# A change to a kernel

A Trainium2 kernel in Tile. Each change is traced through the code before it is run; then its result is given, and at the end why.

## The inputs

From the reference program:

~~~python
D_MODEL = 1024
BATCH = 1
SEQ = 1024
DEPTH = 1
DEC_BATCH = 1
DEC_SEQ = 64
PAST_LEN = 512
CHUNK = 64
Q_BLOCK = 128
NORM_EPS = 1e-6
SSM_D_INNER = 2 * D_MODEL
SSM_HEAD_DIM = 64
SSM_HEADS = SSM_D_INNER // SSM_HEAD_DIM
SSM_GROUPS = 4
SSM_HEADS_PER_GROUP = SSM_HEADS // SSM_GROUPS
SSM_D_STATE = 128
SSM_CONV = 4
SSM_CONV_DIM = SSM_D_INNER + 2 * SSM_GROUPS * SSM_D_STATE
DT_MIN = 1e-3
DT_MAX = 1e-1
ATT_HEADS = 8
ATT_HEAD_DIM = 64
ATT_QK_WIDTH = 2 * ATT_HEADS * ATT_HEAD_DIM
ATT_V_WIDTH = ATT_HEADS * 2 * ATT_HEAD_DIM
ROPE_THETA = 500000.0
ROT_DIM = ATT_HEAD_DIM // 4
D_FF = 2816
FFN_CONV = 3
IN_SIZES = (SSM_D_INNER, SSM_CONV_DIM, SSM_HEADS, ATT_QK_WIDTH, ATT_QK_WIDTH, ATT_V_WIDTH, D_MODEL, D_MODEL)
IN_WIDTH = sum(IN_SIZES)
kernel_name = "hybrid_ssd_diffattn_convffn_stream_step"
~~~

The reference program's inputs, by name, type and shape:

~~~text
x_prompt: float32 [1, 1024, 1024]
x_sample: float32 [1, 64, 1024]
cache_k: float32 [1, 1, 512, 16, 64]
cache_v: float32 [1, 1, 512, 8, 128]
state_ssm: float32 [1, 1, 32, 64, 128]
state_ssm_conv: float32 [1, 1, 3, 3072]
state_ffn_conv: float32 [1, 1, 2, 2816]
norm_mix_w: float32 [1, 1024]
w_in: float32 [1, 1024, 10272]
ssm_conv_w: float32 [1, 4, 3072]
ssm_conv_b: float32 [1, 3072]
ssm_dt_bias: float32 [1, 32]
ssm_a_log: float32 [1, 32]
ssm_d: float32 [1, 32]
ssm_norm_w: float32 [1, 2048]
q_norm_w: float32 [1, 64]
k_norm_w: float32 [1, 64]
lambda_q1: float32 [1, 64]
lambda_k1: float32 [1, 64]
lambda_q2: float32 [1, 64]
lambda_k2: float32 [1, 64]
subln_w: float32 [1, 128]
w_branch_ssm: float32 [1, 2048, 1024]
w_branch_attn: float32 [1, 1024, 1024]
w_out: float32 [1, 1024, 1024]
norm_ffn_w: float32 [1, 1024]
w_up: float32 [1, 1024, 5632]
ffn_conv_w: float32 [1, 3, 2816]
ffn_conv_b: float32 [1, 2816]
w_down: float32 [1, 2816, 1024]
~~~

## The kernel

This version passes the check below. Parts that the changes do not touch are left out, as marked.

~~~python
import math
from itertools import chain
from contextlib import ExitStack
import concourse.bass as bass
import concourse.tile as tile
from concourse import mybir
from concourse._compat import with_exitstack
F32 = mybir.dt.float32
R32 = mybir.dt.float32r
AF = mybir.ActivationFunctionType
ALU = mybir.AluOpType
AX = mybir.AxisListType
PSUM = bass.MemoryType.PSUM
DRAM = bass.MemoryType.DRAM
P = 128
D = 1024
KT = D // P
TP, TS = 1024, 64
T = TP + TS
PAST = 512
WIDE = ((0, 384), (384, 384), (768, 320))
HT = T // 2
W2, O2 = (272, 272), (0, 272)
CH = tuple((HT * c + O2[s], W2[s]) for c in range(2) for s in range(2))
UNIT = 363.0
EPS = 1e-6
LAMBDA_INIT = 0.8 - 0.6 * math.exp(0.0)
NEG = -1.0e30
DFF = 2816
FT = DFF // P
NORM = (128, 256, 192, 192, 192, 128)
LN_EXP = "natural_log_exp_and_others"
DOWN = (8, 8, 6)
ORD = (0, 1, 5, 2, 3, 4, 6)
QW = T // 4
ROWS = dict(fa=4, fb=4, fu=4, fs=2, fp=3, fh=2)
LANDING = 4
PARTS = ("b11", "t2", "b21", "t3", "t1", "t4", "b22")
FPADW = 2 + TP + 2 + TS
FCONVW = FPADW - 2
CONV_TILES = 24
B_Q, B_K, B_V, B_Z, B_X, B_G = 0, 8, 16, 20, 36, 60
WMAX = 4 * (256 + 16)
ATT_FIRST = (3, 0, 2, 1, 7, 5, 6, 4, 8)
ATT_ORDER = (3, 7, 0, 6, 1, 5, 2, 4, 8)
BG = 8
TURNS = ((0, 1), (2,), (3,), (4,), (5,), (6, 7))
SOON = 150
LEAD = 2
APART = 2
ROOTS = ((0, 1), (1, 3), (3, 6), (6, 9))
QUICK = 400
AT = 4
DEEP = 1
PROBS = 4
RAW = 6
IN_ROWS = dict(fa=4, fs=2, fu=2, fp=3, fc=3, fx=4, ss=2)
ZS = 4
AHEAD_IN = 100
AHEAD = 100
ZR = 3
LAST = 200
FIRST = 4
ATT_STEPS = 1.12
SCAN_STEPS = 1.03
BRANCH_AT = 1
def group(g):
    return 16 + g, 20 + g, *range(4 * g, 4 * g + 4)
ORDER = (("c", group(0)), ("g", (11, 10)), ("c", group(1)), ("g", (9, 8)), ("c", group(2)), ("c", group(3)))
INPUT = [(k, i) for k in "qk" for i in range(4)] + [("z", i) for i in range(8)] + [("g", i) for i in (1, 2, 3, 6, 7)]
Q_DONE = 3
O_MIX, O_FFN, O_CW, O_CB, O_SN, O_D = 0, 8, 16, 112, 136, 152
O_QN, O_KN, O_FW, O_FB, O_CS = 168, 176, 184, 250, 272
O_FS, O_DTB, O_AL, O_SUB, O_LAM = 344, 388, 420, 452, 580
N_PRM = 836
@with_exitstack
def hybrid_layer(ctx: ExitStack, tc: tile.TileContext, xT, xt, prm, cst, rope, wvd, win, wbs, wba, wout, wup, wdn,
                 ckT, cv, st0, yT, kT, v, ssm, conv, ffn):
    nc = tc.nc
    V, S, G, PE = nc.vector, nc.scalar, nc.gpsimd, nc.tensor
    act = S.activation
    load = nc.sync.dma_start
    send = nc.scalar.dma_start
    dram = ctx.enter_context(tc.tile_pool(name="dram", bufs=1, space=DRAM))
    cp = ctx.enter_context(tc.tile_pool(name="cp", bufs=1))
    def scratch(name, shape, dt=F32):
        return dram.tile(shape, dt, name=name, tag=name)
    q_st, k_st = (scratch(n, [2 * D, T]) for n in ("q_st", "k_st"))
    q_r, k_r = (scratch(n, [D, T]) for n in ("q_r", "k_r"))
    c_st = scratch("c_st", [2 * D, PAST])
    p_sc = {n: scratch(f"p_{n}", [4 * P, HT]) for n in ("t3", "t1", "t4", "b22", "b12")}
    m_sc, n_sc = scratch("m_sc", [D, T]), scratch("n_sc", [D, T])
    x_sc = scratch("x_sc", [3 * D, T])
    o_sc, y_sc = scratch("o_sc", [2 * D, T]), scratch("y_sc", [3 * D, T])
    z_sc, g_sc = scratch("z_sc", [2 * D, T]), scratch("g_sc", [2 * D, T])
    a_sc = scratch("a_sc", [9, 32, P])
    r_sc = scratch("r_sc", [9, P])
    h_sc = scratch("h_sc", [DFF, T])
    t_sc = scratch("t_sc", [DFF, T])
    par = cp.tile([P, N_PRM], F32, name="par")
    con = cp.tile([P, 4 * P], F32, name="con")
    ident, ones, tri, blk = (con[:, i * P : (i + 1) * P] for i in range(4))
    eps_t = cp.tile([P, 1], F32, name="eps_t")
    V.memset(eps_t, EPS)
    def col(o):
        return par[:, o : o + 1]
    pm = ctx.enter_context(tc.tile_pool(name="pm", bufs=2, space=PSUM))
    more, at_bank = (None, 0), 0
    def acc(w):
        nonlocal at_bank
        pool, n = more
        at_bank = (at_bank + 1) % (n + 2)
        pool, tag = (pool, "mx") if at_bank < n else (pm, "mm")
        t = pool.tile([P, 512], F32, name=tag, tag=tag)
        return t[:, :w]
    wp, wide = tc.alloc_tile_pool(name="wp0", bufs=1, side="right"), WMAX
    extra, turn, ahead, quick = None, 0, AHEAD_IN, QUICK
    def weight_tiles(k, m, pool=None):
        nonlocal turn
        if pool is None:
            turn = (turn + 1) % 3
        p, b = (pool, 1) if pool is not None else (extra, 1) if extra is not None and turn == 0 else (wp, 2)
        w = p.tile([P, wide], F32, name="w_f", tag="w_f", bufs=b)
        hi = p.tile([P, wide], R32, name="w_hi", tag="w_hi", bufs=b)
        lo = p.tile([P, wide], R32, name="w_lo", tag="w_lo", bufs=b)
        return [t[:, : k * m].rearrange("p (k m) -> p k m", k=k) for t in (w, hi, lo)]
    def weights(block, k, m, pool=None):
        w, hi, lo = weight_tiles(k, m, pool)
        with tc.high_priority(ahead):
            load(out=w, in_=block.rearrange("p (k m) -> p k m", k=k))
            S.copy(hi, w)
            V.tensor_tensor(out=lo, in0=w, in1=hi, op=ALU.subtract)
        return hi, lo
    seen = {}
    def after(*names):
        pins = ExitStack()
        for n in names:
            pins.enter_context(tc.issue_after(seen[n].ins))
        return pins
    def product(ps, terms):
        n = len(terms)
        for i, (a_hi, a_lo, b_hi, b_lo) in enumerate(terms):
            PE.matmul(ps, a_hi, b_hi, start=i == 0, stop=False)
            PE.matmul(ps, a_hi, b_lo, start=False, stop=False)
            PE.matmul(ps, a_lo, b_hi, start=False, stop=i == n - 1)
    def product_over(ps, w_hi, w_lo, rows_of):
        product(ps, [(w_hi[:, k], w_lo[:, k], *rows_of[k]) for k in range(KT)])
    def project(block, evac):
        w_hi, w_lo = weights(block, KT, P)
        for (c, w), rows_of in zip(CH, plain):
            ps = acc(w)
            product_over(ps, w_hi, w_lo, rows_of)
            with tc.high_priority(ahead):
                evac(ps, c, w)
            yield w
    def units_of(name, s, at=None):
        pool = un1 if (at or name)[0] == "b" else un2
        return [pool.tile([P, 4, W2[s]], R32, name=f"{name}{s}{x}", tag=f"{at or name}{s}{x}") for x in range(2)]
    def k_rows(parts, c, s):
        return [[t[:, k % 4] for t in parts[f"b{k // 4 + 1}{c + 1}", s]] for k in range(KT)]
    def branch(halves, side, src, wts, gates, adds, out):
        def next_to(m, c, w):
            tiles = []
            for d, r0 in ([(g_sc, gates)] if gates is not None else []) + [(d, 0) for d in adds]:
                t = side()[:, :w]
                load(out=t, in_=d[r0 + P * m : r0 + P * (m + 1), c : c + w])
                tiles.append(t)
            return tiles
# ... lines 169 to 206 left out
    def store(dst):
        return lambda m, c, t: load(out=dst[P * m : P * (m + 1), c : c + t.shape[1]], in_=t)
    def run(gen):
        for _ in gen:
            pass
    def rstd_of(pool, out, mean, w, tag, scale=1.0, top=384, t=None):
        t = t or [pool.tile([P, top], F32, name=f"{tag}{i}", tag=f"{tag}{i}") for i in range(2)]
        u, r = (x[: out.shape[0], :w] for x in t)
        act(u, mean, AF.Ln, bias=eps_t[: out.shape[0]], scale=scale)
        act(r, u, AF.Exp, scale=-0.5)
        seen["root"] = act(u, r, AF.Square, scale=math.sqrt(0.5 * scale))
        V.scalar_tensor_tensor(u, mean, EPS / scale, u, ALU.add, ALU.mult)
        V.scalar_tensor_tensor(out, u, -1.5, r, ALU.add, ALU.mult)
    dq = tc.alloc_tile_pool(name="dq", bufs=1)
    nacum, decs = (dq.tile([P, 9, 32], F32, name=n) for n in ("nacum", "decs"))
    dtt = dq.tile([P, 2, 9, 32], F32, name="dtt")
    dt_tok, dtw = dtt[:, 0], dtt[:, 1]
    conv_o = dq.tile([P, CONV_TILES, 6], F32, name="conv_o")
    xn_pool = tc.alloc_tile_pool(name="xn", bufs=1)
    xn = [[xn_pool.tile([P, KT, w], R32, name=f"xn_{u}{x}", tag=f"{u}{x}") for u in ("hi", "lo")] for x, (c, w) in enumerate(WIDE)]
    rr = tc.alloc_tile_pool(name="rr", bufs=1)
    rrow, rt = rr.tile([P, T], F32, name="rrow"), rr.tile([9, P], F32, name="rt")
    s1 = ExitStack()
    ps1 = None
    psv = tc.alloc_tile_pool(name="psv", bufs=6, space=PSUM)
    more = psv, 6
    def stat(w):
        t = ps1.tile([P, 512], F32, name="st", tag="st")
        return t[:, :w]
    nx = tc.alloc_tile_pool(name="nx", bufs=1, side="right")
    st = tc.alloc_tile_pool(name="st", bufs=1, side="right")
    extra = tc.alloc_tile_pool(name="wx1", bufs=1, side="right")
    first = tc.alloc_tile_pool(name="wx0", bufs=1, side="right")
    rtok = dq.tile([P, 9], F32, name="rtok")
# ... lines 241 to 245 left out
    def plain_rows():
        c = 0
        for x, w in enumerate(NORM):
            xc = nx.tile([P, KT, max(NORM)], F32, name="xc", tag="xc", bufs=4)
# ... lines 250 to 262 left out
    def token_roots():
        V.memset(rtok, 1.0)
        for a, b in ROOTS:
            for i in range(a, b):
                n = min(P, T - i * P)
                t = nx.tile([P, D], F32, name="xt", tag="xt", bufs=9)
                load(out=t[:n], in_=xt[P * i : P * i + n, :])
                act(t[:n], t[:n], AF.Square, accum_out=rtok[:n, i : i + 1])
            rstd_of(nx, rtok[:, a:b], rtok[:, a:b], b - a, "nt", 1.0 / D, 9)
            yield
    def staged(name):
        return st.tile([P, 384], F32, name=name, tag="zr", bufs=ZR)
    def values(f, w2, dt=None):
        m = 256 if dt is None else 272
        for i in range(9):
            n = min(P, T - i * P)
            ps = acc(m)[:n]
            hi, lo = (t[:, :, P * (i % 3) : P * (i % 3) + n] for t in xn[i // 3])
# ... lines 281 to 332 left out
    ps1 = s1.enter_context(tc.tile_pool(name="ps1", bufs=1, space=PSUM))
    more = s1.enter_context(tc.tile_pool(name="psx", bufs=5, space=PSUM)), 5
# ... lines 335 to 339 left out
    wp, wide = tc.alloc_tile_pool(name="wp", bufs=1, side="right"), 4 * 256
    extra = None
    un1 = tc.alloc_tile_pool(name="xq", bufs=1, side="right")
    st = tc.alloc_tile_pool(name="st", bufs=1, side="right")
    raw = tc.alloc_tile_pool(name="raw", bufs=1, side="right")
# ... lines 345 to 348 left out
    load(out=r_sc, in_=rt)
    load(out=rrow, in_=r_sc.rearrange("a b -> (a b)")[:T].unsqueeze(0).to_broadcast([P, T]))
    w2 = [weights(win[B_V + u], 4, 256) for u in range(2)]
    third = values(2, by_k(w2))
    places = units_of("b22", 0), units_of("b22", 1)
    w3 = []
    for u in range(2):
        w = wp.tile([P, wide], F32, name="w_f", tag="w_f", bufs=2)[:, :1024]
# ... lines 357 to 364 left out
    def split(hi, lo, src):
        S.copy(hi, src)
        V.tensor_tensor(out=lo, in0=src, in1=hi, op=ALU.subtract)
    def cols(s):
        return slice(O2[s], O2[s] + W2[s])
# ... lines 370 to 374 left out
    def raw_row(name):
        return raw.tile([P, T], F32, name=name, tag="raw", bufs=RAW)
# ... lines 377 to 384 left out
        def put(n, src):
            for s in range(2):
                split(*(y[:, k] for y in parts[n, s]), src[:, cols(s)])
        put("b11", b11)
        V.tensor_tensor(out=t1, in0=b12, in1=b11, op=ALU.subtract)
        put("b21", b21)
        yield
        V.tensor_tensor(out=t2, in0=b22, in1=t1, op=ALU.subtract)
        V.tensor_tensor(out=t3, in0=b22, in1=b12, op=ALU.subtract)
        V.tensor_tensor(out=t4, in0=b21, in1=t2, op=ALU.subtract)
# ... lines 395 to 402 left out
    wq8 = cp.tile([P, 8], F32, name="wq8")
# ... lines 404 to 409 left out
    un2 = tc.alloc_tile_pool(name="xd", bufs=1)
    rows_l = tc.alloc_tile_pool(name="rl", bufs=1)
    rows_r = tc.alloc_tile_pool(name="rg", bufs=1, side="right")
    def row(tag, name, dt=F32):
        if tag in ("fa", "fs", "fu"):
            w = {"fa": KT * P, "fs": 4 * P, "fu": HT}[tag]
            return rows_l.tile([P, w], dt, name=name, tag=tag, bufs=IN_ROWS[tag])
        w = {"ss": T}.get(tag, HT)
        return rows_r.tile([P, w], dt, name=name, tag=tag, bufs=IN_ROWS[tag])
    def couple(t, n=2):
        return t[:, : n * QW].rearrange("p (a t) -> p a t", a=n)
    def left_parts(blocks, early=None, by=G, order=(0, 1, 2, 3)):
        a = []
        for src in blocks:
            w = wp.tile([P, wide], F32, name="w_f", tag="w_f", bufs=2)
# ... lines 425 to 431 left out
        def own(src):
            t = row("fa", "wh", R32)
            hi, lo = t[:, :n], t[:, 4 * P : 4 * P + n]
            split(hi, lo, src)
            return hi, lo
        def shared():
            t = [wp.tile([P, wide], R32, name=x, tag=x, bufs=2) for x in ("w_hi", "w_lo")]
            for i, src in enumerate((s1, q22)):
                hi, lo = (x[:, 512 * i : 512 * i + n] for x in t)
                split(hi, lo, src)
                yield 4 + i, (hi, lo)
# ... lines 443 to 456 left out
        hi, lo = (wp.tile([P, wide], R32, name=x, tag=x, bufs=2)[:, :n] for x in ("w_hi", "w_lo"))
        split(hi, lo, s2)
        yield 6, (hi, lo)
    def more_left(f):
        x = next(coming, None)
        if x is not None:
            left.setdefault(f, {})[x[0]] = x[1]
    made, quarter = {}, {}
    def quarter_places():
        for names in (("q11", "q21"), ("q22", "q12")):
            w = wp.tile([P, wide], F32, name="w_f", tag="w_f", bufs=2)
            for i, q in enumerate(names):
                quarter[q] = w[:, 512 * i : 512 * (i + 1)]
    def make_left(x, what, blocks):
# ... lines 471 to 501 left out
        elif what == 6:
            hi, lo = (wp.tile([P, wide], R32, name=y, tag=y, bufs=2)[:, :n] for y in ("w_hi", "w_lo"))
        else:
            if len(made[x]) == 7:
                made[x].append([wp.tile([P, wide], R32, name=y, tag=y, bufs=2) for y in ("w_hi", "w_lo")])
# ... lines 507 to 528 left out
    FIRST_BLOCK = dict(q=B_Q, k=B_K, z=B_Z, g=B_G)
    LATER = {1: "t1", 3: "t4", 4: "b22"}
    squares, begun_squares = {}, set()
    def blocks_of(n):
        kind, j = INPUT[n]
        return [win[FIRST_BLOCK[kind] + 2 * j + r] for r in range(2)]
    def plain_left(n):
        hi, lo = weights(blocks_of(n)[0], KT, P)
        return [t.rearrange("p k m -> p (k m)") for t in (hi, lo)]
    def in_parts(n, early=None):
        return left_parts(blocks_of(n), early, V if n < 2 else G)
    def load_part(n, at=None):
        for s in range(2):
            hi, lo = parts[n, s] = units_of(n, s, at)
            seen["part"] = load(out=lo.bitcast(F32), in_=p_sc[n].rearrange("(k p) t -> p k t", p=P)[:, :, cols(s)])
    def split_part(n, *behind):
        with ExitStack() as pins:
            for x in behind:
                pins.enter_context(tc.issue_after(x.ins))
            for s in range(2):
                hi, lo = parts[n, s]
                split(hi, lo, lo.bitcast(F32))
    ripe = []
    def in_pair(n):
        kind, j = INPUT[n]
        u1, u2 = row("fx" if n == 1 else "fu", "u1"), row("fu", "u2")
        banks, out = {}, {}
        def pile(key, p, s, start):
            if start:
                banks[key, s] = acc(W2[s])
            ps, w, b = banks[key, s], left[n][p], parts[PARTS[p], s]
            for k in range(4):
                c = slice(P * k, P * (k + 1))
                for i, (x, y) in enumerate(((0, 0), (0, 1), (1, 0))):
                    seen["mm"] = PE.matmul(ps, w[x][:, c], b[y][:, k], start=start and k == i == 0, stop=k == 3 and i == 2,
                                           skip_group_check=not start)
            return ps
        def to(r, c, s):
            if (r, c) not in out:
                out[r, c] = row("fp", "pre")
            a, w = O2[s], W2[s]
            return out[r, c][:, a : a + w]
# ... lines 571 to 613 left out
    def steps():
# ... lines 615 to 617 left out
        act(e, u, AF.Abs)
        act(e, e, AF.Exp, scale=-1.0)
        V.tensor_scalar_add(t, e, 2.0)
        V.reciprocal(t, t)
        V.tensor_tensor(out=t, in0=t, in1=e, op=ALU.mult)
        V.tensor_tensor(out=t2, in0=t, in1=t, op=ALU.mult)
# ... lines 624 to 629 left out
        V.tensor_scalar_max(u, u, 0.0)
        V.scalar_tensor_tensor(dt_tok, e, 2.0, u, ALU.mult, ALU.add)
        an = four[:, 864:896]
        act(an, par[:, O_AL : O_AL + 32], AF.Exp)
        V.scalar_tensor_tensor(da, dt_tok, -1.0, an.unsqueeze(1).to_broadcast([P, 9, 32]), ALU.mult, ALU.mult)
        V.memset(da[TS:, 8, :], 0.0)
        yield
        flat = lambda x: x.rearrange("p a b -> p (a b)")
        pa = stat(288)
        with tc.issue_after(seen["mm"].ins):
            PE.matmul(pa, tri, flat(da), start=True, stop=True)
        V.tensor_scalar(flat(nacum), pa, -1.0, None, ALU.mult)
        yield
        pl = stat(288)
        with tc.issue_after(seen["mm"].ins):
            PE.matmul(pl, ones, flat(da), start=True, stop=True)
        act(flat(decs), pl, AF.Exp)
        V.tensor_tensor(out=flat(dtw), in0=pl, in1=flat(nacum), op=ALU.add)
        act(dtw, dtw, AF.Exp)
        V.tensor_tensor(out=dtw, in0=dtw, in1=dt_tok, op=ALU.mult)
        V.tensor_scalar_max(dt_tok, dt_tok, 1e-37)
        act(dt_tok, dt_tok, AF.Ln)
        V.tensor_tensor(out=nacum, in0=nacum, in1=dt_tok, op=ALU.add)
        yield
        for c, w in WIDE:
            af = row("fc", "af")[:32, :w]
            pf = stat(512)
            with tc.issue_after(seen["mm"].ins):
                for i in range(c // P, -(-(c + w) // P)):
                    n = min(P, T - i * P)
                    PE.matmul(pf[:32, i * P - c : i * P - c + n], da[:n, i], tri[:n, :n], start=True, stop=True)
            V.tensor_copy(af, pf[:32, :w])
            m = (min(c + w, TP) - c) // P
            load(out=a_sc[c // P : c // P + m].rearrange("c h t -> h c t"), in_=af[:, : P * m].rearrange("h (c t) -> h c t", t=P))
            if c + w > TP:
                load(out=a_sc[8, :, :TS], in_=af[:, P * m : P * m + TS])
            yield
    def one_by_one(gen):
        while True:
            with after("copy", "read"):
                if next(gen, 0) == 0:
                    return
            yield 2
# ... lines 673 to 712 left out
    def finishing(kind):
# ... lines 714 to 732 left out
        def rows_at(y, r0, j, n, c, w):
            return y[r0 + P * j : r0 + P * (j + n), c : c + w].rearrange("(j p) t -> p j t", p=P)
        def part(j, c):
            def fetch():
                x = row("fx", "x")
                G.dma_start(out=x, in_=d[P * j : P * (j + 1), c : c + HT])
                return x
            def scale(x):
                V.scalar_tensor_tensor(x, x, wcol(j), rs[:, c : c + HT], ALU.mult, ALU.mult)
                return x.unsqueeze(1)
            at = j, 1, c, HT
            return job(fetch, scale, lambda: row("fc", "xh", R32)[:, :HT].unsqueeze(1), rows_at(to, 0, *at), rows_at(to, D, *at),
                       *(() if keep is None else (rows_at(keep, 0, *at), lambda: row("fc", "xl")[:, :HT].unsqueeze(1))))
        def turned(c):
            t = None
            def fetch():
                x, cosine = couple(row("fx", "x")), couple(row("fc", "rp"))
                G.dma_start(out=x, in_=d[0 : 2 * P, c : c + QW].rearrange("(j p) t -> p j t", p=P))
                G.dma_start(out=cosine, in_=rope[:, :, c : c + QW])
                return x, cosine
            def scale(both):
                nonlocal t
                x, cosine = both
                for j in range(2):
                    V.scalar_tensor_tensor(x[:, j], x[:, j], wcol(j), rs[:, c : c + QW], ALU.mult, ALU.mult)
                co, si = (cosine[:, i].unsqueeze(1).to_broadcast([P, 2, QW]) for i in range(2))
                t = row("fc", "rt")
                y = couple(t)
# ... lines 761 to 775 left out
    def cached_keys():
        def part(j):
            def fetch():
                x = row("fx", "x")[:, :PAST]
                G.dma_start(out=x, in_=ckT[P * j : P * (j + 1), :])
                return x
            return job(fetch, None, lambda: row("fc", "xh", R32)[:, :PAST], *(c_st[D * u + P * j : D * u + P * (j + 1), :] for u in range(2)))
        for j in range(KT):
            yield part(j)
    def begun_in(n):
        u = in_pair(n)
        next(u)
        return u
# ... lines 789 to 821 left out
    beside = chain(cached_keys(), one_by_one(steps()))
    for n in range(1, len(INPUT)):
        blocks = blocks_of(n + 1) if n + 1 < len(INPUT) else None
        u = pairs[1] if n == 1 else begun_in(n)
        for at, (p, s) in enumerate(rest if n == 1 else [(p, s) for p in range(7) for s in range(2)]):
# ... lines 827 to 833 left out
            take_turn(at)
            if n + 1 == len(INPUT) and at == 3:
                load_part("b12")
            elif n + 1 == len(INPUT) and at == 9:
                split_part("b12", seen["copy"], seen["read"])
        del left[n]
# ... lines 840 to 849 left out
    st = tc.alloc_tile_pool(name="st", bufs=1, side="right")
    cv_pool = tc.alloc_tile_pool(name="cv", bufs=1, side="right")
    s1.close()
    more = None, 0
    def gate_tiles(tiles):
        for j in tiles:
            def evac(ps, c, w):
                gt = staged("gt")[:, :w]
                if j < KT:
                    S.copy(gt, ps)
                else:
                    seen["tanh"] = act(gt, ps, AF.Tanh, scale=0.5)
                seen["stored"] = load(out=g_sc[P * j : P * (j + 1), c : c + w], in_=gt)
            yield from project(win[B_G + j], evac)
    def conv_tiles(tiles):
        for f in tiles:
            tail = pre = None
            def evac(ps, c, w):
                nonlocal tail, pre
                first = c % HT == 0
                if first:
                    pre = cv_pool.tile([P, HT + 6], F32, name="pre", tag="pre", bufs=2)
# ... lines 872 to 875 left out
                at = 3 + c % HT
                n = min(w, TP - c)
                S.copy(pre[:, at : at + n], ps[:, :n])
                if n < w:
# ... lines 880 to 883 left out
                c -= QW
                n, m = min(HT, TP - c), HT
                tail = pre[:, n : n + 3]
                if n < HT:
# ... lines 888 to 890 left out
                cc = cv_pool.tile([P, HT + 3], F32, name="cc", tag="cc", bufs=2)
                cw = lambda i: col(O_CW + 4 * f + i)
                act(cc[:, :m], pre[:, :m], AF.Identity, bias=col(O_CB + f), scale=cw(0))
                for i in range(1, 4):
                    V.scalar_tensor_tensor(cc[:, :m], pre[:, i : i + m], cw(i), cc[:, :m], ALU.mult, ALU.add)
# ... lines 896 to 901 left out
    def stream():
        for kind, which in ORDER:
            if kind == "g" and which[0] < KT:
                with tc.issue_after(seen["tanh"].ins):
                    S.preload_act_table_set(LN_EXP)
            yield from {"c": conv_tiles, "g": gate_tiles}[kind](which)
        two = [gate_tiles([j]) for j in (1, 0)]
        for _ in CH:
            for u in two:
                yield next(u)
    filler, spare = stream(), 0.0
    def fill(rate):
        nonlocal spare
        spare += rate
        while spare > 0:
            w = next(filler, None)
            if w is None:
                break
            spare -= w / UNIT
    with (tc.tile_pool(name="ak", bufs=1) as ak, tc.tile_pool(name="at", bufs=1) as at,
          tc.tile_pool(name="psc", bufs=1, space=PSUM) as psc, tc.tile_pool(name="psa", bufs=1, space=PSUM) as pa):
        def head_tiles(h):
            def fetch(name, n, b, parts):
                t = ak.tile([P, n], R32, name=name, tag=name, bufs=b)
                for lo, src in parts:
                    load(out=t[lo : lo + src.shape[0]].bitcast(F32), in_=src)
                return t
# ... lines 929 to 934 left out
            def component(c, x):
                a, b = sides[x]
                for to, name, parts in ((q_t, "q", q_src(c)), (kh_t, "kh", twice(k[c], 0)), (kl_t, "kl", twice(k[c], 1))):
                    to[c] = to[c] or [None] * 2
                    to[c][x] = fetch(f"{name}_{x}", b - a, 3, [(lo, src[:, a:b]) for lo, src in parts])
            def past(u, to, name):
                for c in range(2):
                    to[c] = fetch(name, PAST, 2, twice(ck[c], u))
            v_t = ak.tile([P, 9, P], F32, name="v_t", tag="v_t", bufs=2)
            cv_t = ak.tile([P, 4, P], F32, name="cv_t", tag="cv_t")
            def values_of():
                load(out=v_t[:, :8], in_=v[0:TP, P * h : P * (h + 1)].rearrange("(a p) e -> p a e", p=P))
                load(out=v_t[:TS, 8], in_=v[TP:T, P * h : P * (h + 1)])
            def cached():
                past(0, ch_t, "ch_t")
                past(1, cl_t, "cl_t")
                load(out=cv_t, in_=cv[:, P * h : P * (h + 1)].rearrange("(a p) e -> p a e", p=P))
# ... lines 952 to 964 left out
        def attend(h, i, tiles, o_t, ssq, s0):
            q_t, kh_t, kl_t, ch_t, cl_t, v_t, cv_t = tiles
            n = min(P, T - i * P)
            nk = P * (i + 1) if i < 8 else PAST + TS
            sm = at.tile([P, 2], F32, name="sm", tag="sm", bufs=4)
            mx = at.tile([P, 2], F32, name="mx", tag="mx", bufs=4)
            both = None
            sc = []
            for c in range(2):
                if nk <= 512:
                    if both is None:
                        both = psc.tile([P, 1024], F32, name="sc", tag="sc", bufs=2)
                    ps = both[:, 512 * c : 512 * c + 512]
                else:
                    ps = psc.tile([P, 1024], F32, name="sc", tag="sc", bufs=2)
                sc.append(ps)
                for a in range(0, nk, 512):
                    b = min(512, nk - a)
                    if i < 8:
                        r_hi, r_lo = kh_t[c][a // 512][:, :b], kl_t[c][a // 512][:, :b]
# ... lines 985 to 1000 left out
            for c in range(2):
                p_t = at.tile([P, 1024], F32, name="p_t", tag="p_t", bufs=PROBS)
                dst = s0[:n, i : i + 1] if c == 0 else sm[:n, 0:1]
                act(p_t[:n, :nk], sc[c][:n, :nk], AF.Exp, bias=mx[:n, c : c + 1], accum_out=dst)
                pr.append(p_t)
            V.reciprocal(sm[:n, 1:2], sm[:n, 0:1])
# ... lines 1007 to 1011 left out
            for b0 in range(0, nb, 4):
                pt = pa.tile([P, 512], F32, name="pt", tag="pt", bufs=2)
                a4 = at.tile([P, 512], F32, name="a_t", tag="a_t", bufs=AT)
                a_t.append(a4)
                full = 0
                for b in range(b0, min(nb, b0 + 4)):
                    kw = min(P, nk - b * P)
                    PE.transpose(pt[:kw, (b - b0) * P : (b - b0) * P + n], pr[1][:n, b * P : b * P + kw], ident[:n, :n])
                    full += kw == P
# ... lines 1021 to 1029 left out
            po = pa.tile([P, 512], F32, name="po", tag="pt", bufs=2)
            for b in range(nb):
                kw = min(P, nk - b * P)
                if i < 8:
                    rhs = v_t[:, b]
# ... lines 1035 to 1042 left out
        def head_out(h, o_t, ssq, s0):
            ms, rs, t0, t1 = (at.tile([P, 9], F32, name=n, tag=n, bufs=2) for n in ("ms", "ors", "on0", "on1"))
# ... lines 1045 to 1047 left out
            act(t0, ms, AF.Ln, scale=1.0 / 128)
            act(t0, t0, AF.Exp, scale=-0.5)
            V.tensor_scalar(ms, ms, -0.5 / 128, None, ALU.mult)
            V.tensor_tensor(out=ms, in0=ms, in1=t0, op=ALU.mult)
            V.tensor_tensor(out=t1, in0=ms, in1=t0, op=ALU.mult)
            V.scalar_tensor_tensor(rs, t1, 1.5, t0, ALU.add, ALU.mult)
            V.tensor_tensor(out=o_t[:, :8], in0=o_t[:, :8], in1=rs[:, :8].unsqueeze(2).to_broadcast([P, 8, P]), op=ALU.mult)
            V.tensor_scalar(o_t[:TS, 8], o_t[:TS, 8], rs[:TS, 8:9], None, ALU.mult)
            yield
            yield
            for b0 in range(0, 9, 4):
                pt = pa.tile([P, 512], F32, name="pt2", tag="pt", bufs=2)
                top = min(9, b0 + 4)
                for i in range(b0, top):
                    n = min(P, T - i * P)
                    PE.transpose(pt[:, (i - b0) * P : (i - b0) * P + n], o_t[:n, i], ident[:n, :n])
                w = min(T, top * P) - b0 * P
                hi, lo = (at.tile([P, 512], R32, name=n, tag="a_t", bufs=AT)[:, :w] for n in ("oh", "ol"))
                act(hi, pt[:, :w], AF.Copy, scale=wcol)
# ... lines 1067 to 1075 left out
        lam = at.tile([P, 4], F32, name="lam")
        lt = at.tile([P, 512], F32, name="lt", tag="a_t", bufs=AT)[:, :64]
        wsub = at.tile([P, P], F32, name="wsub")
        wcol = at.tile([P, 1], F32, name="wcol")
        V.tensor_scalar_mul(wsub, par[:, O_SUB : O_SUB + P], 1.0 - LAMBDA_INIT)
        pw = pa.tile([P, 512], F32, name="pw", tag="pt", bufs=2)
        PE.transpose(pw[:, :P], wsub, ident)
        S.copy(wcol, pw[:, 0:1])
        for i in range(2):
            a = O_LAM + 128 * i
            V.tensor_tensor(out=lt, in0=par[:, a : a + 64], in1=par[:, a + 64 : a + 128], op=ALU.mult)
            V.reduce_sum(lam[:, i : i + 1], lt, axis=AX.X)
            act(lam[:, i : i + 1], lam[:, i : i + 1], AF.Exp)
        nlam = at.tile([P, 1], F32, name="nlam")
        V.tensor_tensor(out=nlam, in0=lam[:, 1:2], in1=lam[:, 0:1], op=ALU.subtract)
        V.tensor_scalar_add(nlam, nlam, -LAMBDA_INIT)
        waiting, ended = [], iter(())
        def settle(n, rate=0.0):
            nonlocal ended
            while len(waiting) > n:
                unit, done = waiting.pop(0)
                next(unit)
                with tc.issue_after(seen["scores"].ins):
                    fill(rate)
                run(unit)
                if done is not None:
                    run(ended)
                    ended = done()
        for h in range(8):
# ... lines 1105 to 1109 left out
            o_t = at.tile([P, 9, P], F32, name="o_t", tag="o_t", bufs=2)
            ssq = at.tile([P, 9], F32, name="ssq", tag="ssq", bufs=2)
            s0 = at.tile([P, 9], F32, name="s0", tag="s0", bufs=2)
# ... lines 1113 to 1121 left out
                if x == 3 and later:
                    later.pop()()
                waiting.append((unit, done))
                settle(DEEP, ATT_STEPS)
                if h == 0 and x < 3:
                    seen["row"] = seen["stored"]
        settle(0)
        run(ended)
    with (tc.tile_pool(name="sin", bufs=1) as sin, tc.tile_pool(name="sp", bufs=1) as sp,
          tc.tile_pool(name="psi", bufs=1, space=PSUM) as psi, tc.tile_pool(name="pss", bufs=1, space=PSUM) as pss):
        more = psi, 1
        def fetch(g, c, w):
            t = sin.tile([P, 6, 384], F32, name="in", tag="in", bufs=2)
            for u in range(2):
                load(out=t[:, u, :w], in_=x_sc[P * (16 + 4 * u + g) : P * (17 + 4 * u + g), c : c + w])
            load(out=t[:, 2:, :w], in_=x_sc[4 * P * g : 4 * P * (g + 1), c : c + w].rearrange("(j p) t -> p j t", p=P))
            return t[:, 0:2], t[:, 2:6]
        def fetch_z(g, c, w):
            z = sin.tile([P, 4, 384], F32, name="zin", tag="zin", bufs=2)[:, :, :w]
            load(out=z, in_=z_sc[4 * P * g : 4 * P * (g + 1), c : c + w].rearrange("(j p) t -> p j t", p=P))
            return z
        def ask(i, g, c, w, o):
            ch, h8 = (c + o) // P, slice(8 * g, 8 * g + 8)
            L = P if ch < 8 else TS
            bc = sin.tile([P, 8, P], F32, name="bc", tag="bc", bufs=4)
            load(out=bc[:, :, :L], in_=a_sc[ch, h8, :L].unsqueeze(0).to_broadcast([P, 8, L]))
            return bc
        def front(g, ch, o, bx, xs, bc):
            L = P if ch < 8 else TS
            cs = slice(o, o + L)
            h8 = slice(8 * g, 8 * g + 8)
            e2 = sp.tile([P, 4, P], F32, name="e2", tag="e2", bufs=3)
            for u in range(2):
                half = slice(64 * u, 64 * u + 64)
                act(e2[half, :, :L], bc.rearrange("p (j u) t -> p u j t", u=2)[half, u, :, :L], AF.Exp)
            tr = psi.tile([P, 512], F32, name="tr", tag="tr")
            for j in range(4):
                PE.transpose(tr[:L, P * j : P * (j + 1)], xs[:, j, cs], ident)
            cb = psi.tile([P, 512], F32, name="cb", tag="cb")
            PE.transpose(cb[:L, 0:P], bx[:, 0, cs], ident)
            PE.matmul(cb[:L, P : P + L], bx[:, 0, cs], bx[:, 1, cs], start=True, stop=True)
            b_cb = sp.tile([P, 2 * P], F32, name="b_cb", tag="b_cb", bufs=3)
            S.copy(b_cb[:L, : P + L], cb[:L, : P + L])
            xx = sp.tile([P, 2, 8, 64], F32, name="xx", tag="xx", bufs=2)
            xdt, xw = xx[:, 0], xx[:, 1]
            tr3 = tr[:L].rearrange("p (e q) -> p e q", e=8)
            S.copy(xdt[:L], tr3)
            V.tensor_tensor(out=xw[:L], in0=tr3, in1=dtw[:L, ch, h8].unsqueeze(2).to_broadcast([L, 8, 64]), op=ALU.mult)
            G.affine_select(bc[:L, :, :L], bc[:L, :, :L], [[0, 8], [1, L]], ALU.is_ge, -1e30, base=0, channel_multiplier=-1)
            for e in range(8):
                act(bc[:L, e, :L], bc[:L, e, :L], AF.Exp, bias=nacum[:L, ch, 8 * g + e : 8 * g + e + 1])
            V.tensor_tensor(out=bc[:L, :, :L], in0=bc[:L, :, :L], in1=b_cb[:L, P : P + L].unsqueeze(1).to_broadcast([L, 8, L]), op=ALU.mult)
            return L, cs, bc, e2, b_cb, xdt, xw
        def back(g, ch, bx, y, state, start, L, cs, bc, e2, b_cb, xdt, xw):
            h8 = slice(8 * g, 8 * g + 8)
            yi = psi.tile([P, 4, P], F32, name="yi", tag="yi")
            for e in range(8):
                u = 64 * (e % 2)
                PE.matmul(yi[u : u + 64, e // 2, :L], xdt[:L, e], bc[:L, e, :L], start=True, stop=True)
            if ch == 8:
                state = start
            if state is not None:
                ye = pss.tile([P, 4, P], F32, name="ye", tag="ye")
                for j in range(4):
                    PE.matmul(ye[:, j, :L], state[:, P * j : P * (j + 1)], bx[:, 1, cs], start=True, stop=True)
                V.tensor_tensor(out=y[:, :, cs], in0=ye[:, :, :L], in1=e2[:, :, :L], op=ALU.mult)
                V.tensor_tensor(out=y[:, :, cs], in0=y[:, :, cs], in1=yi[:, :, :L], op=ALU.add)
            else:
                S.copy(y[:, :, cs], yi[:, :, :L])
            up = pss.tile([P, 512], F32, name="stp", tag="stp")
            PE.matmul(up, b_cb[:L, :P], xw[:L].rearrange("p e q -> p (e q)"), start=True, stop=True)
            new = sp.tile([P, 512], F32, name="state", tag="state", bufs=2)
            if state is None:
                S.copy(new, up)
            else:
                G.tensor_tensor(out=new.rearrange("p (e q) -> p e q", e=8), in0=state.rearrange("p (e q) -> p e q", e=8),
                                in1=decs[:, ch, h8].unsqueeze(2).to_broadcast([P, 8, 64]), op=ALU.mult)
                V.tensor_tensor(out=new, in0=new, in1=up, op=ALU.add)
            if ch >= 7:
                ends.append((ssm[ch - 7, :, 512 * g : 512 * (g + 1)], new))
            return new
        def gated(g, c, w, xs, zt, y):
            for j in range(4):
                V.scalar_tensor_tensor(y[:, j], xs[:, j, :w], col(O_D + 4 * g + j), y[:, j], ALU.mult, ALU.add)
            V.tensor_tensor(out=y, in0=y, in1=zt, op=ALU.mult)
            act(zt, y, AF.Square)
            V.tensor_tensor(out=zt[:, 0:2], in0=zt[:, 0:2], in1=zt[:, 2:4], op=ALU.add)
            V.tensor_tensor(out=zt[:, 0], in0=zt[:, 0], in1=zt[:, 1], op=ALU.add)
        def normed(g, c, w, xs, zt, y):
            ps = psi.tile([P, 512], F32, name="gst", tag="cb")[:, :w]
            PE.matmul(ps, ones, zt[:, 0], start=True, stop=True)
            rs = sp.tile([P, 384], F32, name="grs", tag="grs", bufs=2)[:, :w]
            with tc.high_priority(ahead):
                S.copy(rs, ps)
            rstd_of(sp, rs, rs, w, "gn", 1.0 / 512)
            return rs
        def scaled(g, c, w, xs, zt, y, rs):
            for j in range(4):
                V.scalar_tensor_tensor(y[:, j], y[:, j], col(O_SN + 4 * g + j), rs, ALU.mult, ALU.mult)
            if g >= 2:
# ... lines 1222 to 1233 left out
        def scan():
# ... lines 1235 to 1242 left out
            def begin(n):
                if n == len(steps):
                    return None
                if n and n + 2 < len(steps):
                    asked.append(ask(*steps[n + 2]))
                i, g, c, w, o = steps[n]
                return front(g, (c + o) // P, o, *got[i], asked[n])
            coming = begin(0)
            for n, (i, g, c, w, o) in enumerate(steps):
# ... lines 1252 to 1255 left out
                if c == 0 and o == 0:
                    state = None
                    start = sp.tile([P, 512], F32, name="start", tag="start")
# ... lines 1259 to 1261 left out
                if o == 0:
                    y = sp.tile([P, 4, 384], F32, name="y", tag="y", bufs=2)
# ... lines 1264 to 1266 left out
                if o == 2 * P and due is not None:
                    scaled(*due, rs)
                    if i + 1 < len(spans):
                        gates.append(fetch_z(*spans[i + 1]))
                if c + o + P >= min(c + w, T):
                    due = g, c, w, xs, gates[i], y[:, :, :w]
                    if i + 1 == len(spans):
# ... lines 1274 to 1284 left out
        def side():
            return bs.tile([P, 384], F32, name="b_g", tag="b_g", bufs=BG)
        def branch_tiles():
            nonlocal bs
            cv_pool.release()
            bs = tc.alloc_tile_pool(name="bs", bufs=1, side="right")
            yield from branch(True, side, o_sc, wba, D, (), store(m_sc))
            yield from branch(True, side, y_sc[: 2 * D], wbs[0], None, (), store(n_sc))
        bs, late = None, chain(filler, branch_tiles())
        for i in scan():
            if i == BRANCH_AT and late is not None:
                filler, late = late, None
            fill(SCAN_STEPS)
        load(out=conv, in_=conv_o)
    dq.release()
    psf = ctx.enter_context(tc.tile_pool(name="psf", bufs=1, space=PSUM))
    more = ctx.enter_context(tc.tile_pool(name="psm", bufs=5, space=PSUM)), 5
    run(filler)
    units = tc.alloc_tile_pool(name="un", bufs=1)
    def unit(pool, tag):
        return pool.tile([P, 4, QW], R32, name=tag, tag=tag)
    mix = [[[unit(units, f"m{q}{h}{x}") for x in range(2)] for h in range(2)] for q in range(4)]
    def mixed(m, c, t):
        w = t.shape[1]
        for q in range(c // QW, -(-(c + w) // QW)):
            a, b = max(c, QW * q), min(c + w, QW * (q + 1))
            hi, lo = (u[:, m % 4, a - QW * q : b - QW * q] for u in mix[q][m // 4])
            S.copy(hi, t[:, a - c : b - c])
            V.tensor_tensor(out=lo, in0=t[:, a - c : b - c], in1=hi, op=ALU.subtract)
# ... lines 1314 to 1319 left out
    beyond = tc.alloc_tile_pool(name="un2", bufs=1, side="right")
    rows = tc.alloc_tile_pool(name="rw", bufs=1)
# ... lines 1322 to 1325 left out
    def row(tag, name, dt=F32):
        w = {"fa": 4 * QW, "fb": 4 * QW + 8, "fp": 2 * QW + 4}.get(tag, 2 * QW)
        return rows.tile([P, w], dt, name=name, tag=tag, bufs=ROWS[tag])
    x1 = [[] for _ in range(4)]
    sums = [None] * 4
    B = {}
    kept = {}
    def kept_weights(block, at):
        w = wp.tile([P, wide], F32, name="w_f", tag="w_f", bufs=2)[:, :1024]
        hi, lo = (unit(*u).rearrange("p a t -> p (a t)")[:, :1024] for u in home[at])
        with tc.high_priority(ahead):
            load(out=w, in_=block)
            split(hi, lo, w)
        return hi, lo
# ... lines 1340 to 1367 left out
    def norm(q):
        ps = psf.tile([P, 512], F32, name="st2", tag="st2")[:, :QW]
        for i, s in enumerate(sums[q]):
            PE.matmul(ps, ones, s, start=i == 0, stop=i == 1)
        t = [row("fu", "n2") for _ in range(2)]
        rs = t[1][:, :QW]
        rstd_of(rows, rs, ps, QW, "n2", 1.0 / D, t=t)
        yield
        for k in range(KT):
            x = x1[q][k // 4][:, k % 4]
            V.scalar_tensor_tensor(x, x, col(O_FFN + k), rs, ALU.mult, ALU.mult)
    def part(name, s, src):
        hi, lo = B[name, s] = [unit(*at) for at in home[name, s]]
        split(hi, lo, src)
# ... lines 1382 to 1384 left out
        V.tensor_tensor(out=b11, in0=b12, in1=b11, op=ALU.subtract)
        V.tensor_tensor(out=t2, in0=b22, in1=b11, op=ALU.subtract)
        part("t2", s, t2)
        yield
        V.tensor_tensor(out=b12, in0=b22, in1=b12, op=ALU.subtract)
# ... lines 1390 to 1393 left out
        V.tensor_tensor(out=b21, in0=b21, in1=t2, op=ALU.subtract)
# ... lines 1395 to 1397 left out
    def up_parts(f, early=None):
        return left_parts([wup[f + r * FT] for r in range(2)], early, V if f < 2 else G, (0, 2, 1, 3) if f == 1 else (0, 1, 2, 3))
    def first_half():
        for q in range(2):
            yield from norm(q)
            yield
            part("b11", q, x1[q][0])
            yield
            part("b21", q, x1[q][1])
            yield
# ... lines 1408 to 1436 left out
    def pair(f):
# ... lines 1438 to 1444 left out
        def pile(key, p, s, start):
            if start:
                banks[key, s] = acc(QW)
            ps, w, b = banks[key, s], left[f][p], B[PARTS[p], s]
            for k in range(4):
                c = slice(P * k, P * (k + 1))
                for i, (x, y) in enumerate(((0, 0), (0, 1), (1, 0))):
                    PE.matmul(ps, w[x][:, c], b[y][:, k], start=start and k == i == 0, stop=k == 3 and i == 2,
                              skip_group_check=not start)
            return ps
        def gate(h):
            n = 544 + 2 * h
            cc = both[:, 548 * h : 548 * h + 548]
            cw = lambda i: col(O_FW + 3 * f + i)
            act(cc[:, :n], pre[h][:, :n], AF.Identity, bias=col(O_FB + f), scale=cw(0))
            for i in range(1, 3):
                V.scalar_tensor_tensor(cc[:, :n], pre[h][:, i : i + n], cw(i), cc[:, :n], ALU.mult, ALU.add)
            act(cc[:, :n], cc[:, :n], AF.Silu)
            return cc
        def put(h, cc):
            for o, d, n in ((0, 0, 544),) if h == 0 else ((0, 0, 480), (480, 482, 64)):
                (V if f + 1 == FT else G).tensor_tensor(out=hb[h][:, o : o + n], in0=hb[h][:, o : o + n], in1=cc[:, d : d + n], op=ALU.mult)
            load(out=h_sc[P * f : P * (f + 1), 544 * h : 544 * (h + 1)], in_=hb[h][:, :544])
# ... lines 1468 to 1498 left out
    def begun(f):
        u = pair(f)
        next(u)
        return u
# ... lines 1503 to 1532 left out
    SOURCE = {0: (h_sc, 0, 0), 1: (t_sc, 1, 1), 2: (h_sc, 1, 0), 3: (t_sc, 0, 1), 4: (t_sc, 0, 0), 5: (t_sc, 1, 0), 6: (h_sc, 1, 1)}
    parts, held, spare = {}, {}, []
    landing, turn = [], [0]
    def landed():
        turn[0] += 1
        if landing and turn[0] % 3 and landing[0][0] <= turn[0]:
            with tc.issue_after(seen["copy"].ins), tc.issue_after(seen["read"].ins):
                split(*landing.pop(0)[1:])
    def right_part(g, p, s, at):
        n = DOWN[g] // 2
        d, half, c = SOURCE[p]
        r = P * (first[g] + n * half)
        hi, lo = [unit(*x) if at is not None else couple(row("fb", "ph", R32), 4) for x in at or (0, 1)]
        hi, lo = hi[:, :n], lo[:, :n]
        raw = lo.bitcast(F32)
        load(out=raw, in_=d[r : r + P * n, QW * (2 * c + s) : QW * (2 * c + s + 1)].rearrange("(k p) t -> p k t", p=P))
        landing.append([turn[0] + LANDING, hi, lo, raw])
        parts[g, s, p] = hi, lo
        held[s, p] = at
# ... lines 1552 to 1565 left out
    def down_blocks(i):
        g, m = divmod(i, 4)
        n = P * DOWN[g]
        return [wdn[:, o : o + n] for o in (1024 * first[g] + n * r for r in (m, m + 4))]
    def token_major(x):
        return x + 1 == FT or x >= FT and (x - FT) % 4 in (0, 3)
    add_to = nc.gpsimd.dma_start
    def down_pair(i):
# ... lines 1574 to 1578 left out
        if end:
            base = row("fs", "yb")[:, : 2 * QW]
            load(out=base, in_=yT[P * m : P * (m + 1), 2 * QW :])
        def quadrant(p, tag):
            if p not in out:
                out[p] = row(tag, "yq")[:, : 2 * QW]
            return out[p]
        def send(p, s, r, c):
            a, b = (0, 2 * QW) if not end else (QW * s, QW * (s + 1))
            if s == 1 or end:
                add_to(out=yT[P * (m + 4 * r) : P * (m + 4 * r + 1), 544 * c + a : 544 * c + b], in_=out[p][:, a:b],
                       accum_op=ALU.add)
        at = yield
        while at is not None:
# ... lines 1593 to 1613 left out
            elif p == 4:
# ... lines 1615 to 1617 left out
                if end:
                    V.tensor_tensor(out=u2[:, qs], in0=base[:, qs], in1=u2[:, qs], op=ALU.add)
                send(4, s, 1, 1)
            if p == 5 and not apart or p == 3 and apart:
# ... lines 1622 to 1681 left out
def pack(inputs):
    import numpy as np
    A = {k: np.asarray(a) for k, a in inputs.items()}
    def blocks(w, m=P):
        k, n = w.shape
        return np.ascontiguousarray(w.reshape(k // P, P, n // m, m).transpose(2, 1, 0, 3).reshape(n // m, P, -1))
    def rows(v):
        return v.reshape(-1, P).T
# ... lines 1690 to 1735 left out
_OUTS = [((D, T), "float32"), ((D, T), "float32"), ((T, D), "float32"), ((2, P, 2 * D), "float32"),
# ... lines 1737 to 1750 left out
def kernel(**inputs):
# ... lines 1752 to 1758 left out
    for name, a in pack(inputs).items():
        arrays[f"in_{name}_dram"] = a
        args.append(nc.dram_tensor(f"in_{name}_dram", a.shape, _mybir.dt.from_np(a.dtype), kind="ExternalInput").ap())
    for i, (shape, dtype) in enumerate(_OUTS):
        dt = _mybir.dt.from_np(_np.dtype(dtype))
        args.append(nc.dram_tensor(f"out_{i}_dram", shape, dt, kind="ExternalOutput").ap())
# ... lines 1765 to 1769 left out
~~~

## The check

Each version is built for the chip and then run in the instruction-level simulator with its race detector on. The run must end, and the outputs must be finite and agree with the reference within bounds. A version can fail by a data race, a semaphore race, a deadlock, NaN or inf, wrong values, a read of memory that it has not written, or a refusal by the build. The simulator fills memory that was never written with NaN and refuses most reads of bytes that still belong to an earlier tile. Tile gives a tile its slot at its first write; tiles of one tag take their slots in the order in which the code first writes them, while other ready work may be reordered; a deadlock over slots is found when the kernel is built.

## Change 1, to the kernel above

~~~diff
--- before.py
+++ after.py
@@ -62,12 +62,12 @@
 LAST = 200
 FIRST = 4
 ATT_STEPS = 1.12
-SCAN_STEPS = 1.03
-BRANCH_AT = 1
+SCAN_STEPS = 1.17
+BRANCH_AT = 2
 def group(g):
     return 16 + g, 20 + g, *range(4 * g, 4 * g + 4)
-ORDER = (("c", group(0)), ("g", (11, 10)), ("c", group(1)), ("g", (9, 8)), ("c", group(2)), ("c", group(3)))
-INPUT = [(k, i) for k in "qk" for i in range(4)] + [("z", i) for i in range(8)] + [("g", i) for i in (1, 2, 3, 6, 7)]
+ORDER = (("c", group(0)), ("g", (11, 10)), ("c", group(1)), ("g", (9, 8)), ("c", group(2)), ("c", group(3)), ("g", (3, 2)))
+INPUT = [(k, i) for k in "qk" for i in range(4)] + [("z", i) for i in range(8)] + [("g", i) for i in (2, 3, 6, 7)]
 Q_DONE = 3
 O_MIX, O_FFN, O_CW, O_CB, O_SN, O_D = 0, 8, 16, 112, 136, 152
 O_QN, O_KN, O_FW, O_FB, O_CS = 168, 176, 184, 250, 272
@@ -1167,9 +1167,10 @@
             tr3 = tr[:L].rearrange("p (e q) -> p e q", e=8)
             S.copy(xdt[:L], tr3)
             V.tensor_tensor(out=xw[:L], in0=tr3, in1=dtw[:L, ch, h8].unsqueeze(2).to_broadcast([L, 8, 64]), op=ALU.mult)
-            G.affine_select(bc[:L, :, :L], bc[:L, :, :L], [[0, 8], [1, L]], ALU.is_ge, -1e30, base=0, channel_multiplier=-1)
             for e in range(8):
-                act(bc[:L, e, :L], bc[:L, e, :L], AF.Exp, bias=nacum[:L, ch, 8 * g + e : 8 * g + e + 1])
+                G.tensor_scalar(bc[:L, e, :L], bc[:L, e, :L], nacum[:L, ch, 8 * g + e : 8 * g + e + 1], dt_tok[:L, ch, 8 * g + e : 8 * g + e + 1], ALU.add, ALU.min)
+            act(bc[:L, :, :L], bc[:L, :, :L], AF.Exp)
+            G.affine_select(b_cb[:L, P : P + L], b_cb[:L, P : P + L], [[1, L]], ALU.is_ge, 0.0, base=0, channel_multiplier=-1)
             V.tensor_tensor(out=bc[:L, :, :L], in0=bc[:L, :, :L], in1=b_cb[:L, P : P + L].unsqueeze(1).to_broadcast([L, 8, L]), op=ALU.mult)
             return L, cs, bc, e2, b_cb, xdt, xw
         def back(g, ch, bx, y, state, start, L, cs, bc, e2, b_cb, xdt, xw):
~~~

### Trace

1. The diff, hunk by hunk.
   - `SCAN_STEPS` 1.03 to 1.17: how much filler work is emitted per scan yield.
   - `BRANCH_AT` 1 to 2: when `branch_tiles()` is chained on (`cv_pool` release, `bs` allocation, reads of `o_sc` and `y_sc`).
   - `ORDER` gains `("g", (3, 2))`: gate tiles 3 and 2 in the stream (tags `zr`, `w_f`, `w_hi`, `w_lo`, accumulator banks, `g_sc` rows 256..511), and the preload branch in `stream`.
   - `INPUT` loses `("g", 1)`: 21 entries become 20.
   - `front`: the `affine_select` on `bc` and the eight biased `Exp` calls go. Eight `G.tensor_scalar` on `bc` with pointer scalars from `nacum` and `dt_tok` come in, then one `Exp` over `[L, 8, L]` and an `affine_select` on `b_cb[:L, P:P+L]`.

2. Gate coverage. `blocks_of` gives `win[FIRST_BLOCK[kind] + 2 * j + r]`.
   - The old g entries 1, 2, 3, 6, 7 covered tiles 2..7 and 12..15. The stream covered 11, 10, 9, 8, and `two` covered 1 and 0.
   - Now `INPUT` covers 4..7 and 12..15, and the stream covers 11, 10, 9, 8, 3, 2, 1, 0. All 16 tiles appear once.

3. Do tiles 2 and 3 get the same form from the stream as before? `evac` does `S.copy(gt, ps)` for `j < KT`, which stores raw values. The passing code already stores tiles 1 and 0 that way, beside 2..7 from `in_pair`. The consumer in `branch` indexes `g_sc` by `r0 + P * m`. The gate expression of `in_pair` and the consumer's arithmetic are left out. The printed addressing shows all eight tiles read through one path, so a raw tile 2 is treated as a raw tile 1 is. No printed line separates them.

4. The preload branch: `if kind == "g" and which[0] < KT` was false for 11 and 9 and is now true for 3.
   - It needs `seen["tanh"]`. That name is set in `evac` for `j >= KT`, by tiles 11, 10, 9, 8, all earlier in `ORDER`. The key exists.
   - The edge points from an earlier ScalarE instruction to a later one, so it makes no cycle.
   - `LN_EXP` is the set "natural_log_exp_and_others". The Trainium skill, "ScalarE: Activation LUTs", says the back end puts a load before each activation that needs one, so a preload costs time and leaves values alone. Whether the builder takes the call at this point is not visible. Some risk stays.

5. The input loop with 20 entries. `n` runs 1..19, and `n + 1 == len(INPUT)` now selects 19 for `load_part("b12")` at `at == 3` and `split_part` at `at == 9`. `blocks` is None there by the same test. `Q_DONE`, `LATER` and the q and k entries sit at the head, which is unchanged. One pair fewer means 14 fewer calls of `take_turn`. What drains the side jobs lies in lines left out (`take_turn`, 840 to 849), so the tail cannot be traced further.

6. Filler arithmetic. A tile yields four widths of 272, so it costs 1088/363 = 3.0 units.
   - Attention has 8 heads of 9 blocks, about 72 steps at 1.12, giving about 80.6 units or 26.9 tiles. 28 tiles stand ahead of the new pair.
   - About 1.1 tiles of group 3 convolution remain when the scan opens. Their output in `x_sc` belongs to group 3, the last of the groups. No scan read moves ahead of its write by this change.

7. Does `branch_tiles` now read `y_sc` before it is written?
   - Old: about 3.1 stream tiles (9.4 units) remained, then 8 attention branch tiles (24 units). The `y_sc` branch began near 33.4/1.03, fill 32.
   - New: 5.1 tiles (15.4 units), then 24. It begins near 39.4/1.17, fill 34.
   - Groups 0 and 1 end near step 18, plus a lag. The new start is later, and the margin grows.

8. Can the filler run dry before `BRANCH_AT`? What `scan` yields is left out.
   - If it is the span index, index 2 comes after about 6 steps, within the 15.4 units, and nothing runs dry.
   - If it is the group, index 2 comes at 18 steps, or 21 units. `fill` would break on None with `spare` about 6, and later emit about two tiles in a burst. Two branch tiles read `o_sc`, which is complete. The `y_sc` part keeps its unit position.

   `cv_pool.release()` runs only after the old filler is exhausted, because `chain` orders it. `run(filler)` completes the rest. `late` is taken as long as 2 is yielded, and both readings yield it.

9. Scan arithmetic. In `steps`, `nacum` becomes −A_s + ln dt_s, and `dt_tok` becomes ln(max(dt, 1e-37)) in place after `dtw` has used dt.
   - `tensor_scalar` gives min(A_t − A_s + ln dt_s, ln dt_s). For t ≥ s the decay sum is at most 0, because `da` is a product with −exp, so the minimum leaves the value alone up to rounding.
   - For t < s the difference could be large and positive. The minimum holds it at ln dt_s, so `Exp` gives at most dt, finite. Multiplying by a masked zero then gives zero, not NaN.

10. Is the mask turned the right way? `PE.matmul(cb[:L, P : P + L], bx[:, 0, cs], bx[:, 1, cs])` puts s on partitions and t on columns. The pattern `[[1, L]]` with multiplier −1 keeps t − s ≥ 0, which is the old condition with the head dimension dropped. `back` reads only `b_cb[:L, :P]`, which the mask does not touch.

11. Lifetimes. `dt_tok` is `dtt[:, 0]` in `dq`, released after the scan. Its final `Ln` is written in `steps`, which is chained in `beside` with the same generator that writes `nacum`, before that generator's later `nacum` update. The scalar slice is `[L, 1]`. For ch 8, L is 64. Rows 0..63 of column 8 are valid tokens, and `bc` loads `a_sc[ch, h8, :L]` with only 64 columns.

12. Legality. All the GpSimd operands (`bc`, `nacum`, `dt_tok`, `b_cb`) are in SBUF, as PSUM is barred to that engine. `b_cb` was copied from `cb` by ScalarE. Both pointer scalars are fp32, and the argument order matches `V.tensor_scalar(flat(nacum), pa, -1.0, None, ALU.mult)`.

13. Ordering of the new accesses.
   - `e2` reads raw `bc` on ScalarE before the GpSimd in-place writes. Both are tracked on the tile, so the write waits.
   - The "GPSIMD Engine Reference" of the Trainium skill warns only of consecutive Pool instructions where a core reads partitions another wrote. Here each instruction reads its own partitions, and the eight writes hit disjoint columns.
   - The `Exp` after them and the VectorE multiply after the mask are tracked dependencies across engines. No new tile or tag appears, so slots and space in `sp` and `sin` stand.

14. Weighing. The riskiest new access is the `dt_tok` scalar, closed by `act(dt_tok, dt_tok, AF.Ln)` after its last use as dt. The clamp and the moved mask give the same matrix, the gate cover is whole, and the branch reads move later. Residual risk lies in the preload call and in the hidden tail of the input loop with one pair fewer. The forecast is a pass.

Verdict before the run: it passes the check (chance of passing: 82 in 100).

### Result

The version passed the check. It also gave the right result on a Trainium2 chip.

## Why change 1 passed

A near version produced NaN or inf:

~~~text
NonfiniteError: dt.float32@bc_14343_set:[[1024, 128], [1, 1024]]_acted has 511 nonfinite elements, 0.389862060546875%
~~~

From that version to this one:

~~~diff
--- before.py
+++ after.py
@@ -63,10 +63,10 @@
 FIRST = 4
 ATT_STEPS = 1.12
-SCAN_STEPS = 1.03
-BRANCH_AT = 1
+SCAN_STEPS = 1.17
+BRANCH_AT = 2
 def group(g):
     return 16 + g, 20 + g, *range(4 * g, 4 * g + 4)
-ORDER = (("c", group(0)), ("g", (11, 10)), ("c", group(1)), ("g", (9, 8)), ("c", group(2)), ("c", group(3)))
-INPUT = [(k, i) for k in "qk" for i in range(4)] + [("z", i) for i in range(8)] + [("g", i) for i in (1, 2, 3, 6, 7)]
+ORDER = (("c", group(0)), ("g", (11, 10)), ("c", group(1)), ("g", (9, 8)), ("c", group(2)), ("c", group(3)), ("g", (3, 2)))
+INPUT = [(k, i) for k in "qk" for i in range(4)] + [("z", i) for i in range(8)] + [("g", i) for i in (2, 3, 6, 7)]
 Q_DONE = 3
 O_MIX, O_FFN, O_CW, O_CB, O_SN, O_D = 0, 8, 16, 112, 136, 152
@@ -1168,8 +1168,9 @@
             S.copy(xdt[:L], tr3)
             V.tensor_tensor(out=xw[:L], in0=tr3, in1=dtw[:L, ch, h8].unsqueeze(2).to_broadcast([L, 8, 64]), op=ALU.mult)
-            G.tensor_tensor(out=bc[:L, :, :L], in0=bc[:L, :, :L], in1=nacum[:L, ch, h8].unsqueeze(2).to_broadcast([L, 8, L]), op=ALU.add)
+            for e in range(8):
+                G.tensor_scalar(bc[:L, e, :L], bc[:L, e, :L], nacum[:L, ch, 8 * g + e : 8 * g + e + 1], dt_tok[:L, ch, 8 * g + e : 8 * g + e + 1], ALU.add, ALU.min)
             act(bc[:L, :, :L], bc[:L, :, :L], AF.Exp)
             G.affine_select(b_cb[:L, P : P + L], b_cb[:L, P : P + L], [[1, L]], ALU.is_ge, 0.0, base=0, channel_multiplier=-1)
-            V.scalar_tensor_tensor(bc[:L, :, :L], bc[:L, :, :L], 1.0, b_cb[:L, P : P + L].unsqueeze(1).to_broadcast([L, 8, L]), ALU.min, ALU.mult)
+            V.tensor_tensor(out=bc[:L, :, :L], in0=bc[:L, :, :L], in1=b_cb[:L, P : P + L].unsqueeze(1).to_broadcast([L, 8, L]), op=ALU.mult)
             return L, cs, bc, e2, b_cb, xdt, xw
         def back(g, ch, bx, y, state, start, L, cs, bc, e2, b_cb, xdt, xw):
~~~

The easy place to break is the `Exp` over `bc`. The old `affine_select` put -1e30 into the t < s half before `Exp`. This version masks `b_cb` with 0.0 instead, so `Exp` also runs on that half. There the argument A_t − A_s + ln dt_s has a positive decay term that can overflow.

`G.tensor_scalar(..., ALU.add, ALU.min)` caps it at ln dt_s, which `act(dt_tok, dt_tok, AF.Ln)` left in `dt_tok`. `Exp` then gives at most dt, and the zero in `b_cb` removes it. For t ≥ s the decay term is at most 0, so the cap changes nothing beyond rounding.

The near version added `nacum` without a cap and applied `ALU.min` with 1.0 only after `act(bc[:L, :, :L], bc[:L, :, :L], AF.Exp)`. The message names a `bc` tile ending in `_acted`, of 128 × 1024 elements: 511 of 131072 is 0.38986 percent. The only activation in the printed code that writes `bc` is this `Exp`, and 1024 columns are eight heads with L = 128.

The check lists NaN or inf as a failure, and the message names an on-chip tile, not an output: a nonfinite value on the way fails, even where a later line would clamp it and mask it. What the near version gives on a chip is not run.

The trace in hindsight. The forecast was right. Step 9 decided it, with step 10 for the mask's direction.

Step 6 is false in "about 72 steps at 1.12, giving about 80.6 units or 26.9 tiles". With `DEEP = 1` the first `settle` pops nothing and `settle(0)` fills at 0.0. Nine units a head therefore give 71 fills, 79.5 units; with the 4 units of `fill(FIRST)` before the heads that is 83.5 units, which emits all 28 tiles, so none remains, not 1.1.

Step 7 inherits this: 6.4 units, not "9.4", and 12.4, not "15.4". The starts become fills 30 and 32 of 48, since `scan` yields once a step and once a span: near steps 23 and 24 of 36; the new one is still later. Step 8 inherits it too: its "15.4" is 12.4, and its "`spare` about 6" is too low; its conclusion stands.

Steps 3, 5, 7 and 8 leaned on left-out lines of `in_pair`, `take_turn`, `branch` and `scan`. The pass settles step 4's doubt about the preload call and step 5's about the loop's tail.

To carry over. When a causal mask is moved from before an `Exp` to after it, check that every masked-out argument is capped before the `Exp`. A clamp or a zero applied afterwards does not satisfy a check on intermediate values.
